# A change to a kernel

A Trainium2 kernel in Tile for eight cores. Each change is traced through the code before it is run; then its result is given, and at the end why.

## The inputs

From the reference program:

~~~python
D_MODEL = 1024
BATCH = 1
SEQ = 512
DEPTH = 1
D_MIX = D_MODEL
C_CONV = D_MIX // 2
C_POOL = D_MIX - C_CONV
CONV_HEADS = 8
CONV_WIDTH = 31
POOL_WINDOWS = (2, 4, 8, 16)
N_POOL_GROUPS = len(POOL_WINDOWS)
POOL_GROUP = C_POOL // N_POOL_GROUPS
D_IN = 2 * C_CONV + C_POOL
D_FF = ((8 * D_MODEL // 3 + 255) // 256) * 256
RMS_EPS = 1e-6
LN_EPS = 1e-5
DEPTH_2 = 2
CHUNK = 64
Q_BLOCK = 128
N_A_LAYERS = DEPTH_2 // 2
N_B_LAYERS = DEPTH_2 - N_A_LAYERS
HEAD_DIM = 64
FOX_HEADS = D_MODEL // HEAD_DIM
DIFF_HEADS = D_MODEL // (2 * HEAD_DIM)
DIFF_V_DIM = 2 * HEAD_DIM
D_FF_2 = 2816
CONV_WIDTH_2 = 3
ROPE_THETA = 10000.0
RMS_EPS_2 = 1e-5
DN_ALPHA = (2 * DEPTH_2) ** 0.25
DN_BETA = (8 * DEPTH_2) ** -0.25
_drawn_inputs = setup_float32
def setup_float32(seed=0):
    out = dict(first_inputs(seed))
    for name, value in second_inputs(seed + 1).items():
        if name != "x":
            out[name + "_2"] = value
    return out
def setup_float32(seed=0):
    import zlib
    import numpy as np
    out = dict(_drawn_inputs(seed))
    spreads = {}
    factors = {'b_in': 5.846, 'ln_b': 5.491, 'b_subln_g_2': 8.0, 'ffn_conv_b_2': 6.331}
    for name, (base, spread) in spreads.items():
        noise = np.random.default_rng([zlib.crc32(name.encode()), seed]).standard_normal(out[name].shape)
        drawn = base * np.exp(spread * noise) if base else spread * noise
        out[name] = __import__('jax').numpy.asarray(drawn.astype(out[name].dtype))
    for name, factor in factors.items():
        out[name] = (out[name] * factor).astype(out[name].dtype)
    return out
def setup_inputs():
    return {k: jnp.asarray(v).astype(jnp.bfloat16) for k, v in setup_float32(0).items()}
~~~

## The kernel

This version passes the check below. Parts that the changes do not touch are left out, as marked.

~~~python
import math
import ml_dtypes
import numpy as np
import concourse.bass as bass
from concourse import mybir
BF = mybir.dt.bfloat16
F32 = mybir.dt.float32
I32 = mybir.dt.int32
A = mybir.AluOpType
ACT = mybir.ActivationFunctionType
AX = mybir.AxisListType
GROUPS = [list(range(8))]
ALL = ("core_a", "core_b", "hbm")
ALPHA = 4 ** 0.25
LAM0 = 0.8 - 0.6 * math.exp(-0.3)
MAGIC = 0x5F3759DF
NEG = -1.0e30
FM = [(0, 128), (128, 128), (256, 96)]
def input_shard_spec():
    return {
# ... lines 21 to 25 left out
        "ffn_w_out_2": (None, ALL, None),
        "a_b_f_2": (None, ALL),
    }
def _const_pack():
    p = np.arange(128)
    ident = np.eye(128)
    perm = np.zeros((128, 128))
    perm[p ^ 32, p] = 1.0
    causal = np.where(p[None, :] <= p[:, None], 0.0, NEG)
    chunk = np.where(p[None, :] // 64 <= p[:, None] // 64, 0.0, NEG)
    ones_d = np.full((128, 128), 1.0 / 1024)
    ones_c = np.full((128, 128), 1.0 / 512)
# ... lines 38 to 65 stand in the diff
        ap = es.enter_context(tc.sbuf_pool(name="acts", bufs=1))
        sp = es.enter_context(tc.sbuf_pool(name="small", bufs=2))
        mixer = ExitStack()
        pm = es.enter_context(tc.psum_pool(name="pm", bufs=4))
        pt = es.enter_context(tc.psum_pool(name="pt", bufs=2))
        pst = es.enter_context(tc.psum_pool(name="pst", bufs=2))
# ... lines 72 to 92 stand in the diff
            ("sub", ins["b_subln_g_2"][0], 1),
        ]:
# ... lines 95 to 155 stand in the diff
            s[axis] = n
            return u.to_broadcast(s)
        def rsqrt(xv, n, parts=128):
            yi = sp.tile([128, n], I32, name="rs_y", tag=f"rs_y{n}")
            V.tensor_single_scalar(yi[:parts], xv.bitcast(I32), 1, op=A.logical_shift_right)
# ... lines 161 to 175 stand in the diff
            st = sp.tile([128, nch, 2, nt], BF, name="st", tag=f"st{nch}_{nt}")
            nc.scalar.activation(st[:, :, 0, :], src32, ACT.Square)
            if mean:
                V.tensor_copy(st[:, :, 1, :], src32)
            ps = pst.tile([128, 2, nt], F32, name="stp", tag="st")
            for c in range(nch):
                nc.tensor.matmul(ps[:, 0:k, :], ones, st[:, c, 0:k, :], start=(c == 0), stop=(c == nch - 1))
            return ps
        def norm(src32, nch, nt, ones, eps, g, b, out, mean):
            ps = stats(src32, nch, nt, ones, mean)
            var = sp.tile([128, nt], F32, name="var", tag=f"var{nt}")
            d = sp.tile([128, nch, nt], F32, name="nd", tag=f"nd{nch}_{nt}")
            if mean:
                m = sp.tile([128, nt], F32, name="mn", tag=f"mn{nt}")
                V.tensor_copy(m[:], ps[:, 1, :])
                m2 = sp.tile([128, nt], F32, name="m2", tag=f"m2{nt}")
                V.tensor_tensor(m2[:], m[:], m[:], A.mult)
                V.scalar_tensor_tensor(var[:], ps[:, 0, :], eps, m2[:], op0=A.add, op1=A.subtract)
                V.tensor_single_scalar(var[:], var[:], eps, op=A.max)
                rstd = rsqrt(var[:], nt)
                V.tensor_tensor(d[:], src32, bc(m[:], nch, 1), A.subtract)
                V.tensor_tensor(d[:], d[:], bc(g, nt), A.mult)
                V.tensor_tensor(d[:], d[:], bc(rstd, nch, 1), A.mult)
                V.tensor_tensor(out, d[:], bc(b, nt), A.add)
            else:
                V.tensor_single_scalar(var[:], ps[:, 0, :], eps, op=A.add)
                rstd = rsqrt(var[:], nt)
                V.tensor_tensor(d[:], src32, bc(g, nt), A.mult)
                V.tensor_tensor(out, d[:], bc(rstd, nch, 1), A.mult)
        def gather(src, h, name):
            dst = ap.tile([128, 8, 256], BF, name=f"G{h}", tag=f"G{h}")
            with tc.collective(replica_groups=GROUPS, shared_outs=[dst[:]], sems=1, stream=f"s{h}") as c:
                inc = c.remote_dma_broadcast_einops(dst[:], src, remote_sem=c.sems[0], repeat="R p f -> S p R f")
                c.wait_inc(c.sems[0], inc, acquire=[dst[:]])
            return dst
        def scatter(src, h):
            dst = ap.tile([128, 256], BF, name=f"R{h}", tag=f"R{h}")
            with tc.collective(replica_groups=GROUPS, shared_outs=[dst[:]], shared_ins=[src], sems=1, stream=f"s{h}") as c:
                inc = c.remote_dma_broadcast_einops(dst[:], src, remote_sem=c.sems[0], reduce="R p S f -> S p f", op=A.add)
                c.wait_inc(c.sems[0], inc, acquire=[dst[:]], acquire_for_writing=[src])
            return dst
        def project(h, w, rhs, ksizes):
            src = ap.tile([128, 8, 256], BF, name=f"src{h}", tag=f"src{h}")
            for d2 in range(4):
                po = pm.tile([128, 2, 256], F32, name="po", tag="mm")
                for j in range(2):
                    dm = d2 * 2 + j
                    for i, kn in enumerate(ksizes):
                        nc.tensor.matmul(po[:, j, :], w(i, kn, dm), rhs(i, kn), start=(i == 0), stop=(i == len(ksizes) - 1))
                for j in range(2):
                    dm = d2 * 2 + j
                    o = src[:, :, dm * 32:(dm + 1) * 32]
                    i_ = po[:, j, :].rearrange("p (s t) -> p s t", s=8)
                    if j == 0:
                        nc.scalar.copy(o, i_)
# ... lines 231 to 344 stand in the diff
                for j in range(2):
                    nc.tensor.transpose(tp[32 * q:32 * q + 32, j, :], yb[:, 2 * q + j, :], ident, tile_position=(0, 32 * q))
            fo = ap.tile([128, 256], BF, name=f"fo{h}", tag=f"fo{h}")
            V.tensor_copy(fo[:], tp[:].rearrange("p a b -> p (a b)"))
            og = gather(fo[:], h, "o")
# ... lines 350 to 354 left out
        def finish_rms(h, R, g):
            V.tensor_tensor(res[h][:], res[h][:], R[:].rearrange("p (c t) -> p c t", c=8), A.add)
            norm(res[h][:], 8, 32, ones_d, 1e-6, g, None, res[h][:], False)
            yb = ap.tile([128, 8, 32], BF, name=f"yb{h}", tag=f"yb{h}")
            nc.scalar.copy(yb[:], res[h][:])
            return gather(f2(yb[:]), h, "g")
        def finish_ln(h, R, g, b, last=False):
            V.scalar_tensor_tensor(f2(res[h][:]), f2(res[h][:]), ALPHA, R[:], op0=A.mult, op1=A.add)
            norm(res[h][:], 8, 32, ones_d, 1e-5, g, b, res[h][:], True)
            yb = ap.tile([128, 8, 32], BF, name=f"yb{h}", tag=f"yb{h}")
# ... lines 365 to 368 left out
        def ffn(i, h, Gh, conv=None):
            wg, wu, wd = ffn_w[i]
            hm = ap.tile([128, 3, 256], BF, name=f"hm{h}", tag=f"hm{h}")
            for m, (o, n) in enumerate(FM):
# ... lines 373 to 381 left out
                else:
                    U, cw = conv
                    t = sp.tile([128, 2, 256], F32, name="ct")
                    base = 2 + 256 * h
                    for j in range(2):
                        cw0 = lambda q: cw[:n, j * 12 + m * 4 + q:j * 12 + m * 4 + q + 1]
                        uu = U[:n, m, j, :]
                        nc.scalar.copy(uu[:, base:base + 256], pg[:n, j, :])
                        V.tensor_scalar(t[:n, j, :], uu[:, base:base + 256], cw0(2), cw0(3), op0=A.mult, op1=A.add)
                        V.scalar_tensor_tensor(t[:n, j, :], uu[:, base - 1:base + 255], cw0(1), t[:n, j, :], op0=A.mult, op1=A.add)
                        V.scalar_tensor_tensor(t[:n, j, :], uu[:, base - 2:base + 254], cw0(0), t[:n, j, :], op0=A.mult, op1=A.add)
                    nc.scalar.activation(s[:n], t[:n, 0, :], ACT.Silu)
                    V.tensor_tensor(hm[:n, m, :], s[:n], t[:n, 1, :], A.mult)
            return project(h, lambda i_, kn, dm: wd[:kn, i_, dm * 128:(dm + 1) * 128], lambda i_, kn: hm[:kn, i_, :], [n for _, n in FM])
        m0, m1, selc = cc_[:, 0:1], cc_[:, 1:2], cc_[:, 2:3]
        QA = [lp.tile([128, 512], BF, name=f"QA{i}") for i in range(2)]
        KA = [lp.tile([128, 512], BF, name=f"KA{i}") for i in range(2)]
        ones512 = lp.tile([128, 512], F32, name="ones512")
        V.memset(ones512[:], 1.0)
        V.tensor_scalar(QA[0][64:128, :], ones512[64:128, :], selc[64:128], None, op0=A.mult)
        V.tensor_scalar(QA[1][0:64, :], ones512[0:64, :], selc[0:64], None, op0=A.mult)
        wfx = lp.tile([128, 8, 128], BF, name="wfx")
        V.tensor_copy(wfx[:, :, 0:64], wf[:, :, 1:2].to_broadcast([128, 8, 64]))
        V.tensor_copy(wfx[:, :, 64:128], wf[:, :, 0:1].to_broadcast([128, 8, 64]))
        bff = wp.tile([128, 1], F32, name="bff")
        V.tensor_copy(bff[:], bfx[:])
        Vt = lp.tile([128, 4, 128], BF, name="Vt")
        Cc = lp.tile([128, 512], F32, name="Cc")
        def proj(w, Gh, tag="mm"):
            p = pm.tile([128, 256], F32, name="pj", tag=tag)
            for k in range(8):
                nc.tensor.matmul(p[:].rearrange("p (s t) -> p s t", s=8), w(k), act(Gh, k), start=(k == 0), stop=(k == 7))
            return p
        def vproj(w, Gh, dst, h):
            p = proj(lambda k: w[:, k, :], Gh)
            vt = sp.tile([128, 256], BF, name="vt")
            nc.scalar.copy(vt[:], p[:])
            tp = pt.tile([128, 256], BF, name="vtp", tag="pt")
            for tt in range(2):
                nc.tensor.transpose(tp[:, tt * 128:(tt + 1) * 128], vt[:, tt * 128:(tt + 1) * 128], ident)
            V.tensor_copy(dst[:, 2 * h:2 * h + 2, :], tp[:].rearrange("p (a b) -> p a b", a=2))
        def softmax_rows(lhsT, rhs, mask, qt):
            n = (qt + 1) * 128
            S = pm.tile([128, 512], F32, name="S", tag="mm")
# ... lines 426 to 443 left out
        def fox(h, Gh):
# ... lines 445 to 469 left out
            for qt in (2 * h, 2 * h + 1):
                O = sp.tile([128, 128], BF, name="O")
                po = pm.tile([128, 2, 64], F32, name="pO", tag="mm")
                for i in range(2):
                    Pm, l = softmax_rows(QA[i][:, qt * 128:(qt + 1) * 128], KA[i], causal, qt)
                    PT = transpose_rows(Pm, qt)
                    for kt in range(qt + 1):
                        nc.tensor.matmul(po[:, i, :], PT[:, kt * 128:(kt + 1) * 128], Vt[:, kt, i * 64:(i + 1) * 64], start=(kt == 0), stop=(kt == qt))
                    rl = sp.tile([128, 1], F32, name="rl")
                    V.reciprocal(rl[:], l[:])
                    V.tensor_scalar(O[:, i * 64:(i + 1) * 64], po[:, i, :], rl[:], None, op0=A.mult)
                tp = pt.tile([128, 128], BF, name="otp", tag="pt")
                nc.tensor.transpose(tp[:], O[:], ident)
                nc.scalar.copy(OT[:, (qt - 2 * h) * 128:(qt - 2 * h + 1) * 128], tp[:])
            return project(h, lambda i_, kn, dm: wao[:, dm * 128:(dm + 1) * 128], lambda i_, kn: OT[:], [128])
        crp = pt.tile([128, 48], BF, name="crp", tag="pt")
        nc.tensor.transpose(crp[:], crow[:], ident[0:48, 0:48])
        ccol = lp.tile([128, 48], F32, name="ccol")
        V.tensor_copy(ccol[:], crp[:])
        U = lp.tile([128, 3, 2, 514], BF, name="U")
        V.memset(U[:, :, :, 0:2], 0.0)
        lt = wp.tile([128, 2, 64], F32, name="lt")
        lv = lamt[:].rearrange("p (a b c) -> p a b c", a=2, b=2)
        V.tensor_tensor(lt[:], lv[:, :, 0, :], lv[:, :, 1, :], A.mult)
        ls = wp.tile([128, 2], F32, name="ls")
        V.tensor_reduce(ls[:], lt[:], axis=AX.X, op=A.add)
        nc.scalar.activation(ls[:], ls[:], ACT.Exp)
        nlam = wp.tile([128, 1], F32, name="nlam")
        V.scalar_tensor_tensor(nlam[:], ls[:, 1:2], -LAM0, ls[:, 0:1], op0=A.add, op1=A.subtract)
        subg = wp.tile([128, 1], F32, name="subg")
        V.tensor_single_scalar(subg[:], cv("sub", 1), 1.0 - LAM0, op=A.mult)
        QB = [lp.tile([128, 512], BF, name=f"QB{i}") for i in range(2)]
        KB = lp.tile([128, 512], BF, name="KB")
        V.memset(QB[0][64:128, :], 0.0)
        V.memset(QB[1][0:64, :], 0.0)
        Vb = lp.tile([128, 4, 128], BF, name="Vb")
        def rope(w, Gh, h, scale, outs_):
            hs = slice(h * 256, (h + 1) * 256)
            p = proj(w, Gh)
            raw = sp.tile([128, 256], BF, name="raw")
            nc.scalar.mul(raw[:], p[:], scale)
            ps = pm.tile([128, 256], F32, name="psw", tag="mm")
            nc.tensor.matmul(ps[:], perm, raw[:], start=True, stop=True)
            t1 = sp.tile([128, 256], F32, name="t1")
            V.scalar_tensor_tensor(t1[:], p[:], scale, trig[:, 0, hs], op0=A.mult, op1=A.mult)
            t2 = sp.tile([128, 256], F32, name="t2")
            V.tensor_tensor(t2[:], ps[:], trig[:, 1, hs], A.mult)
            for r, o in outs_:
                V.tensor_tensor(o[r, hs], t1[r], t2[r], A.add)
        def diff(h, Gh):
# ... lines 520 to 523 left out
            for qt in (2 * h, 2 * h + 1):
                n = (qt + 1) * 128
                pl = [softmax_rows(QB[i][:, qt * 128:(qt + 1) * 128], KB, chunkm, qt) for i in range(2)]
# ... lines 527 to 538 left out
                sq = sp.tile([128, 128], F32, name="osq")
                ss = sp.tile([128, 1], F32, name="oss")
                nc.scalar.activation(sq[:], po[:], ACT.Square, accum_out=ss[:])
                V.tensor_scalar(ss[:], ss[:], 1.0 / 128, 1e-5, op0=A.mult, op1=A.add)
                rr = rsqrt(ss[:], 1)
                O = sp.tile([128, 128], BF, name="O")
                V.tensor_scalar(O[:], po[:], rr, None, op0=A.mult)
                tp = pt.tile([128, 128], BF, name="otp", tag="pt")
                nc.tensor.transpose(tp[:], O[:], ident)
                nc.scalar.mul(OT[:, (qt - 2 * h) * 128:(qt - 2 * h + 1) * 128], tp[:], subg[:])
            return project(h, lambda i_, kn, dm: wbo[:, dm * 128:(dm + 1) * 128], lambda i_, kn: OT[:], [128])
        U2 = lp.tile([128, 3, 2, 514], BF, name="U2")
        V.memset(U2[:, :, :, 0:2], 0.0)
        def last(h, R):
            emit(h, finish_ln(h, R, cv("lfg", 8, 8), cv("lfb", 8, 8), last=True))
        stages = [
            (lambda h: ffn(0, h, G[h]), lambda h, R: finish_rms(h, R, cv("g_final", 8))),
            (lambda h: fox(h, G[h]), lambda h, R: finish_ln(h, R, cv("lag", 8), cv("lab", 8))),
            (lambda h: ffn(1, h, G[h], (U, ccol[:, 0:24])), lambda h, R: finish_ln(h, R, cv("lfg", 8), cv("lfb", 8))),
# ... lines 558 to 567 stand in the diff
                    G[1] = stages[i - 1][1](1, R1)
            R1 = R[1]
        stages[-1][1](1, R1)
~~~

## The check

Each version is built for the chip and then run in the instruction-level simulator with its race detector on. The run must end, and the outputs must be finite and agree with the reference within bounds. A version can fail by a data race, a semaphore race, a deadlock, NaN or inf, wrong values, a read of memory that it has not written, or a refusal by the build. The simulator fills memory that was never written with NaN and refuses most reads of bytes that still belong to an earlier tile. Tile gives a tile its slot at its first write; tiles of one tag take their slots in the order in which the code first writes them, while other ready work may be reordered; a deadlock over slots is found when the kernel is built.

## Change 1, to the kernel above

~~~diff
--- before.py
+++ after.py
@@ -38,28 +38,32 @@
     inv = 1.0 / (10000.0 ** (np.arange(0, 64, 2) / 64.0))
     ang = np.arange(512)[None, :] * inv[p % 32][:, None]
     sgn = np.where((p % 64) < 32, -1.0, 1.0)[:, None]
-    first = np.concatenate([ident, ones_d, ones_c], axis=1).astype(ml_dtypes.bfloat16)
+    rep = np.tile(np.eye(64), (2, 1))
+    first = np.concatenate([ident, ones_d, ones_c, rep], axis=1).astype(ml_dtypes.bfloat16)
     rest = np.concatenate([perm, causal, chunk], axis=1).astype(ml_dtypes.bfloat16)
     trig = np.stack([np.cos(ang), np.sin(ang) * sgn], axis=1).astype(np.float32)
     cols = np.zeros((128, 4), np.float32)
     cols[[0, 64], 0] = 1.0
     cols[[1, 65], 1] = 1.0
     cols[[0, 1, 64, 65], 2] = -1.0
-    pool = np.zeros((8, 257), np.float32)
+    pos = np.arange(512)
+    win = [2 << (c // 2) for c in range(8)]
+    cnt = np.stack([1.0 / np.minimum(pos + 1, w) for w in win]).astype(np.float32)
+    sel = np.zeros((8, 128, 8), np.float32)
     for c in range(8):
-        pos = np.concatenate([32 * c + np.arange(32), 256 + 32 * c + np.arange(32)])
-        pool[c, :256] = np.stack([1.0 / np.minimum(pos + 1, w) for w in (2, 4, 8, 16)]).reshape(-1)
-        pool[c, 256] = 0.0 if c == 0 else 1.0
-    return first, rest, trig, cols, pool
+        for j in range(8):
+            sel[c, :, j] = 2 * j + (p >= 64) < win[c]
+    return first, rest, trig, cols, cnt, sel.reshape(1024, 8)
 def kernel(tc, ins, outs):
     nc = tc.nc
     pid = nc.sync.partition_id()
-    first_np, rest_np, trig_np, cols_np, pool_np = _const_pack()
+    first_np, rest_np, trig_np, cols_np, cnt_np, sel_np = _const_pack()
     c_first = nc.inline_tensor(first_np, name="cfirst")
     c_rest = nc.inline_tensor(rest_np, name="crest")
     c_trig = nc.inline_tensor(trig_np, name="ctrig")
     c_cols = nc.inline_tensor(cols_np, name="ccols")
-    c_pool = nc.inline_tensor(pool_np, name="cpool")
+    c_cnt = nc.inline_tensor(cnt_np, name="ccnt")
+    c_sel = nc.inline_tensor(sel_np, name="csel")
     from contextlib import ExitStack
     with ExitStack() as es:
         wp = es.enter_context(tc.sbuf_pool(name="weights", bufs=1))
@@ -72,21 +76,45 @@
         xp = mixer.enter_context(tc.sbuf_pool(name="mixer", bufs=1))
         ld = nc.sync.dma_start
         x = ins["x"][0]
-        xin = xp.tile([128, 1024], BF, name="xin")
-        prev = (pid + 7) % 8
-        cf = wp.tile([128, 3, 128], BF, name="cf")
-        nc.scalar.dma_start(out=cf[:], in_=c_first[:, :].rearrange("p (a b) -> p a b", a=3))
-        ident, ones_d, ones_c = cf[:, 0, :], cf[:, 1, :], cf[:, 2, :]
-        ld(out=xin[0:32, :], in_=x[bass.ds(prev * 32, 32), :])
-        ld(out=xin[32:64, :], in_=x[bass.ds(pid * 32, 32), :])
-        ld(out=xin[64:96, :], in_=x[bass.ds(pid * 32 + 224, 32), :])
-        ld(out=xin[96:128, :], in_=x[bass.ds(pid * 32 + 256, 32), :])
+        ldq = nc.scalar.dma_start
+        xin = xp.tile([128, 4, 1024], BF, name="xin")
+        for t in range(2):
+            ldq(out=xin[:, t, :], in_=x[t * 128:(t + 1) * 128, :])
+        cf = wp.tile([128, 448], BF, name="cf")
+        ldq(out=cf[:], in_=c_first[:, :])
+        ident, ones_d, ones_c, rep = cf[:, 0:128], cf[:, 128:256], cf[0:64, 256:320], cf[:, 384:448]
+        w_in = xp.tile([128, 8, 3, 64], BF, name="w_in")
+        for i in range(3):
+            ld(out=w_in[:, :, i, :], in_=ins["w_in"][0].rearrange("(k p) n -> p k n", p=128)[:, :, bass.ds(pid * 64 + 512 * i, 64)])
+        rowa = xp.tile([64, 128], BF, name="rowa")
+        V = nc.vector
+        V.memset(rowa[:], 0.0)
+        ldq(out=rowa[0:8, :], in_=ins["g_mix"][0].rearrange("(a p) -> a p", p=128))
+        wdw = ins["w_dw"][0]
+        wd2 = wdw[0:30, :].rearrange("(j two) c -> j two c", two=2)
+        for two in range(2):
+            ld(out=rowa[8:23, two * 64:two * 64 + 64], in_=wd2[:, two, bass.ds(pid * 64, 64)])
+        ld(out=rowa[23:24, 0:64], in_=wdw[30:31, bass.ds(pid * 64, 64)])
+        bi = ins["b_in"][0].rearrange("(s a p) -> a s p", s=3, a=8)
+        for two in range(2):
+            ld(out=rowa[24:27, two * 64:two * 64 + 64], in_=bi[bass.ds(pid, 1)].rearrange("o s p -> (o s) p"))
+        ld(out=rowa[27:28, 0:64], in_=ins["b_dw"][0].rearrange("(a p) -> a p", p=64)[bass.ds(pid, 1)])
+        sel = xp.tile([128, 8], F32, name="sel")
+        ld(out=sel[:], in_=c_sel[bass.ds(pid * 128, 128), :])
+        for t in range(2, 4):
+            ldq(out=xin[:, t, :], in_=x[t * 128:(t + 1) * 128, :])
+        icnt = xp.tile([128, 512], F32, name="icnt")
+        ld(out=icnt[64:128, :], in_=c_cnt[bass.ds(pid, 1), :].broadcast_to([64, 512]))
+        xo = xp.tile([64, 1024], BF, name="xo")
+        for h in range(2):
+            ld(out=xo[h * 32:h * 32 + 32, :], in_=x[bass.ds(pid * 32 + h * 256, 32), :])
+        for r, name in ((28, "ln_g"), (36, "ln_b")):
+            nc.gpsimd.dma_start(out=rowa[r:r + 8, 0:64], in_=ins[name][0].rearrange("(a p) -> a p", p=64))
+        nc.gpsimd.dma_start(out=rowa[44:48, :], in_=ins["s_pool"][0].rearrange("(a p) -> a p", p=128))
         rows = wp.tile([128, 128], BF, name="rows")
         ROW = {}
         nrow = 0
         for name, src, n in [
-            ("g_mix", ins["g_mix"][0], 8), ("b_in", ins["b_in"][0], 12), ("b_dw", ins["b_dw"][0], 4),
-            ("ln_g", ins["ln_g"][0], 4), ("ln_b", ins["ln_b"][0], 4), ("s_pool", ins["s_pool"][0], 4),
             ("g_ffn", ins["g_ffn"][0], 8), ("g_final", ins["g_final"][:], 8),
             ("lag", ins["ln_attn_g_2"][:, :].rearrange("a b -> (a b)"), 16), ("lab", ins["ln_attn_b_2"][:, :].rearrange("a b -> (a b)"), 16),
             ("lfg", ins["ln_ffn_g_2"][:, :].rearrange("a b -> (a b)"), 16), ("lfb", ins["ln_ffn_b_2"][:, :].rearrange("a b -> (a b)"), 16),
@@ -95,61 +123,61 @@
             nc.gpsimd.dma_start(out=rows[nrow:nrow + n, :], in_=src.rearrange("(a p) -> a p", p=128))
             ROW[name] = nrow
             nrow += n
-        wdr = xp.tile([124, 128], BF, name="wdr")
-        nc.scalar.dma_start(out=wdr[:], in_=ins["w_dw"][0].rearrange("k (c p) -> (k c) p", p=128))
-        w_in = xp.tile([128, 8, 1536], BF, name="w_in")
-        for k in range(8):
-            ld(out=w_in[:, k, :], in_=ins["w_in"][0][k * 128:(k + 1) * 128, :])
-        plt = wp.tile([128, 257], F32, name="plt")
-        ld(out=plt[:], in_=c_pool[bass.ds(pid, 1), :].partition_broadcast(128) if False else c_pool[bass.ds(pid, 1), :].broadcast_to([128, 257]))
-        w_pool = xp.tile([128, 4, 128], BF, name="w_pool")
-        ld(out=w_pool[:], in_=ins["w_pool"][0].rearrange("g a b -> a g b"))
-        w_out = xp.tile([128, 8, 1024], BF, name="w_out")
-        for k in range(0, 8, 2):
-            ld(out=w_out[:, k:k + 2, :], in_=ins["w_out"][0][k * 128:(k + 2) * 128, :].rearrange("(k p) n -> p k n", p=128))
-        def load_ffn(i, gsrc, usrc, dsrc, pl):
-            wg = pl.tile([128, 8, 352], BF, name=f"wg{i}")
-            wu = pl.tile([128, 8, 352], BF, name=f"wu{i}")
-            wd = pl.tile([128, 3, 1024], BF, name=f"wd{i}")
-            ld(out=wg[:], in_=gsrc)
-            ld(out=wu[:], in_=usrc)
+        wo_c = xp.tile([64, 8, 1024], BF, name="wo_c")
+        ld(out=wo_c[:], in_=ins["w_out"][0][0:512, :].rearrange("(r q) n -> q r n", q=64))
+        w_pool = xp.tile([128, 8, 128], BF, name="w_pool")
+        ld(out=w_pool[64:128], in_=ins["w_pool"][0].rearrange("g a b -> (g a) b").rearrange("(r q) b -> q r b", q=64))
+        wo_p = xp.tile([128, 4, 1024], BF, name="wo_p")
+        ld(out=wo_p[:], in_=ins["w_out"][0][512:1024, :].rearrange("(k p) n -> p k n", p=128))
+        def gate(*tiles):
+            for t in tiles:
+                nc.gpsimd.memset(t, 0.0)
+        def alloc_ffn(i, pl):
+            return (pl.tile([128, 8, 352], BF, name=f"wg{i}"), pl.tile([128, 8, 352], BF, name=f"wu{i}"),
+                    pl.tile([128, 3, 1024], BF, name=f"wd{i}"))
+        def load_gu(w, src, half=None):
+            gate(w[0:1, 0, 0:1])
+            ld(out=w[:], in_=src)
+        def load_down(wd, dsrc):
+            gate(wd[0:1, 0, 0:1], wd[0:1, 2, 0:1])
             ld(out=wd[:, 0:2, :], in_=dsrc[0:256, :].rearrange("(k p) n -> p k n", p=128))
             ld(out=wd[0:96, 2, :], in_=dsrc[256:352, :])
-            return wg, wu, wd
         kp = lambda t: t.rearrange("(k p) n -> p k n", p=128)
-        ffn_w = [load_ffn(0, kp(ins["w_gate"][0]), kp(ins["w_up"][0]), ins["w_down"][0], wp)]
+        fwi = ins["ffn_w_in_2"]
+        def gusrc(l, part):
+            return kp(fwi[l])[:, :, bass.ds(pid * 352 + 2816 * part, 352)]
+        ffn_w = [alloc_ffn(0, wp)]
         awi = kp(ins["a_w_in_2"][0])
         wq = wp.tile([128, 8, 128], BF, name="wq")
         wk = wp.tile([128, 8, 128], BF, name="wk")
         wv = wp.tile([128, 8, 128], BF, name="wv")
         wf = wp.tile([128, 8, 2], BF, name="wf")
-        ld(out=wq[:], in_=awi[:, :, bass.ds(pid * 128, 128)])
-        ld(out=wk[:], in_=awi[:, :, bass.ds(pid * 128 + 1024, 128)])
-        ld(out=wv[:], in_=awi[:, :, bass.ds(pid * 128 + 2048, 128)])
-        ld(out=wf[:], in_=awi[:, :, bass.ds(pid * 2 + 3072, 2)])
         bfx = wp.tile([128, 1], BF, name="bfx")
-        ld(out=bfx[0:64, :], in_=ins["a_b_f_2"][0:1, 1:2].broadcast_to([64, 1]))
-        ld(out=bfx[64:128, :], in_=ins["a_b_f_2"][0:1, 0:1].broadcast_to([64, 1]))
         cr = wp.tile([128, 3, 128], BF, name="cr")
-        ld(out=cr[:], in_=c_rest[:, :].rearrange("p (a b) -> p a b", a=3))
         perm, causal, chunkm = cr[:, 0, :], cr[:, 1, :], cr[:, 2, :]
         cc_ = wp.tile([128, 4], F32, name="cc_")
-        ld(out=cc_[:], in_=c_cols[:, :])
         wao = wp.tile([128, 1024], BF, name="wao")
-        ld(out=wao[:], in_=ins["a_w_out_2"][0])
         crow = wp.tile([48, 128], BF, name="crow")
         nc.vector.memset(crow[:], 0.0)
-        fwi = ins["ffn_w_in_2"]
-        def load_ffn2(l, pl):
-            return load_ffn(l + 1, kp(fwi[l])[:, :, bass.ds(pid * 352, 352)],
-                            kp(fwi[l])[:, :, bass.ds(pid * 352 + 2816, 352)], ins["ffn_w_out_2"][l], pl)
-        for l in range(2):
-            for part in range(2):
-                for m, (o, n) in enumerate(FM):
-                    r = l * 24 + part * 12 + m * 4
-                    ld(out=crow[r:r + 3, 0:n], in_=ins["ffn_conv_w_2"][l][:, bass.ds(pid * 352 + part * 2816 + o, n)])
-                    ld(out=crow[r + 3:r + 4, 0:n], in_=ins["ffn_conv_b_2"][l:l + 1, bass.ds(pid * 352 + part * 2816 + o, n)])
-        V = nc.vector
+        def load_fox():
+            gate(wq[0:1, 0, 0:1])
+            ld(out=wq[:], in_=awi[:, :, bass.ds(pid * 128, 128)])
+            ld(out=wk[:], in_=awi[:, :, bass.ds(pid * 128 + 1024, 128)])
+            ld(out=wv[:], in_=awi[:, :, bass.ds(pid * 128 + 2048, 128)])
+            ld(out=wao[:], in_=ins["a_w_out_2"][0])
+        def load_misc():
+            ld(out=wf[:], in_=awi[:, :, bass.ds(pid * 2 + 3072, 2)])
+            ld(out=bfx[0:64, :], in_=ins["a_b_f_2"][0:1, 1:2].broadcast_to([64, 1]))
+            ld(out=bfx[64:128, :], in_=ins["a_b_f_2"][0:1, 0:1].broadcast_to([64, 1]))
+            ld(out=cr[:], in_=c_rest[:, :].rearrange("p (a b) -> p a b", a=3))
+            ld(out=cc_[:], in_=c_cols[:, :])
+        def load_crow():
+            for l in range(2):
+                for part in range(2):
+                    for m, (o, n) in enumerate(FM):
+                        r = l * 24 + part * 12 + m * 4
+                        ld(out=crow[r:r + 3, 0:n], in_=ins["ffn_conv_w_2"][l][:, bass.ds(pid * 352 + part * 2816 + o, n)])
+                        ld(out=crow[r + 3:r + 4, 0:n], in_=ins["ffn_conv_b_2"][l:l + 1, bass.ds(pid * 352 + part * 2816 + o, n)])
         def bc(t, n, axis=2):
             u = t.unsqueeze(axis)
             s = list(u.shape)
@@ -161,15 +189,12 @@
             V.tensor_scalar(yi[:parts], yi[:parts], -1.0, float(MAGIC), op0=A.mult, op1=A.add)
             y = yi[:parts].bitcast(F32)
             t = sp.tile([128, n], F32, name="rs_t", tag=f"rs_t{n}")
-            for _ in range(3):
+            for _ in range(2):
                 V.tensor_tensor(t[:parts], y, y, A.mult)
                 V.scalar_tensor_tensor(t[:parts], t[:parts], -0.5, xv, op0=A.mult, op1=A.mult)
                 V.scalar_tensor_tensor(y, t[:parts], 1.5, y, op0=A.add, op1=A.mult)
             return y
-        colp = pt.tile([128, 128], BF, name="colp", tag="pt")
-        nc.tensor.transpose(colp[:, 0:nrow], rows[0:nrow, :], ident[0:nrow, 0:nrow])
         col = wp.tile([128, nrow], F32, name="col")
-        V.tensor_copy(col[:], colp[:, 0:nrow])
         cv = lambda name, n, off=0: col[:, ROW[name] + off:ROW[name] + off + n]
         def stats(src32, nch, nt, ones, mean):
             k = 2 if mean else 1
@@ -231,114 +256,163 @@
                     else:
                         V.tensor_copy(o, i_)
             return scatter(src[:], h)
-        xT = xp.tile([128, 8, 128], BF, name="xT")
-        xg = xp.tile([128, 8, 128], BF, name="xg")
-        xsq = xp.tile([128, 8, 128], BF, name="xsq")
-        for q in range(2):
-            tp = pt.tile([128, 4, 128], BF, name="xtp", tag="pt")
-            for j in range(4):
-                k = q * 4 + j
-                nc.tensor.transpose(tp[:, j, :], xin[:, k * 128:(k + 1) * 128], ident)
-            V.tensor_tensor(xg[:, q * 4:q * 4 + 4, :], tp[:], bc(cv("g_mix", 4, q * 4), 128), A.mult)
-            nc.scalar.activation(xsq[:, q * 4:q * 4 + 4, :], tp[:], ACT.Square)
-            nc.scalar.copy(xT[:, q * 4:q * 4 + 4, :], tp[:])
-        ms = pst.tile([128, 128], F32, name="ms", tag="st")
-        for k in range(8):
-            nc.tensor.matmul(ms[:], ones_d, xsq[:, k, :], start=(k == 0), stop=(k == 7))
-        xv = xp.tile([128, 128], F32, name="xv")
-        V.tensor_single_scalar(xv[:], ms[:], 1e-6, op=A.add)
-        xr = rsqrt(xv[:], 128)
-        wdp = pt.tile([128, 124], BF, name="wdp", tag="pt")
-        nc.tensor.transpose(wdp[:], wdr[:], ident[0:124, 0:124])
-        wdt = xp.tile([128, 31, 4], F32, name="wdt")
-        V.tensor_single_scalar(wdt[:].rearrange("p a b -> p (a b)"), wdp[:], 0.5, op=A.mult)
-        diag = [xp.tile([128, 31, 128], BF, name=f"diag{ct}") for ct in range(4)]
-        for ct in range(4):
-            wb = bc(wdt[:, :, ct], 128)
-            if ct < 2:
-                nc.gpsimd.affine_select(out=diag[ct][:], in_=wb, pattern=[[0, 31], [1, 128]],
-                                        compare_op=A.is_equal, fill=0.0, base=0, channel_multiplier=-1)
-            else:
-                V.tensor_tensor(diag[ct][:], bc(ident, 31, 1), wb, A.mult)
-        zp = [pm.tile([128, 4, 128], F32, name=f"z{i}", tag="mm") for i in range(3)]
-        for k in range(8):
-            for i in range(3):
-                for m in range(4):
-                    c0 = i * 512 + m * 128
-                    nc.tensor.matmul(zp[i][:, m, :], w_in[:, k, c0:c0 + 128], xg[:, k, :], start=(k == 0 and m == 0), stop=(k == 7 and m == 3))
-        zs = [xp.tile([128, 4, 128], F32, name=f"zs{i}") for i in range(3)]
-        for i in (1, 0, 2):
-            V.tensor_tensor(zs[i][:], zp[i][:], bc(xr, 4, 1), A.mult)
-            V.tensor_tensor(zs[i][:], zs[i][:], bc(cv("b_in", 4, i * 4), 128), A.add)
-        flag = plt[:, 256:257]
-        u = xp.tile([128, 4, 2, 64], BF, name="u")
-        uf = u[:].rearrange("p c s t -> p (c s t)")
         f2 = lambda t: t.rearrange("p a b -> p (a b)")
-        nc.scalar.activation(zs[1][:], zs[1][:], ACT.Tanh, scale=0.5)
-        V.scalar_tensor_tensor(uf, f2(zs[1][:]), 1.0, f2(zs[0][:]), op0=A.add, op1=A.mult)
-        V.tensor_scalar(u[:, :, 0, 0:32], u[:, :, 0, 0:32], flag, None, op0=A.mult)
-        vp = pm.tile([128, 4, 64], F32, name="vp", tag="mm")
-        for ct in range(4):
-            for k in range(31):
-                nc.tensor.matmul(vp[:, ct, :].rearrange("p (s t) -> p s t", s=2), diag[ct][:, k, :],
-                                 u[:, ct, :, 2 + k:34 + k], start=(k == 0), stop=(k == 30))
-        v32 = xp.tile([128, 4, 64], F32, name="v32")
-        V.tensor_tensor(v32[:], vp[:], bc(cv("b_dw", 4), 64), A.add)
-        vn = xp.tile([128, 4, 64], F32, name="vn")
-        yT = xp.tile([128, 8, 64], BF, name="yT")
-        norm(v32[:], 4, 64, ones_c, 1e-5, cv("ln_g", 4), cv("ln_b", 4), vn[:], True)
-        nc.scalar.activation(yT[:, 0:4, :], vn[:], ACT.Silu)
-        P = nc.gpsimd
-        pz = zs[2][:].rearrange("p g (s t) -> p g s t", s=2)
-        P.tensor_scalar(pz[:, :, 0, 0:32], pz[:, :, 0, 0:32], flag, None, op0=A.mult)
-        cur = pz
-        y4 = wp.tile([128, 4, 64], BF, name="y4")
-        icnt = plt[:, 0:256].rearrange("p (g s t) -> p g s t", g=4, s=2)
-        for g in range(4):
-            w = 1 << g
-            nxt = wp.tile([128, 4, 2, 64], F32, name=f"ws{g}")
-            lo = 2 * w - 1
-            for gg in range(g, 4):
-                P.tensor_tensor(nxt[:, gg, :, lo:64], cur[:, gg, :, lo:64], cur[:, gg, :, lo - w:64 - w], A.add)
-            cur = nxt
-            t = wp.tile([128, 2, 32], F32, name=f"wy{g}")
-            P.tensor_tensor(t[:], cur[:, g, :, 32:64], icnt[:, g], A.mult)
-            P.tensor_tensor(y4[:, g, :].rearrange("p (s t) -> p s t", s=2), t[:], pz[:, g, :, 32:64], A.subtract)
-        pp = pm.tile([128, 4, 64], F32, name="pp", tag="mm")
-        for g in range(4):
-            nc.tensor.matmul(pp[:, g, :], w_pool[:, g, :], y4[:, g, :], start=True, stop=True)
-        V.tensor_tensor(yT[:, 4:8, :], pp[:], bc(cv("s_pool", 4), 64), A.mult)
-        hp = pm.tile([128, 8, 64], F32, name="hp", tag="mm")
-        for dm in range(8):
-            for k in range(8):
-                nc.tensor.matmul(hp[:, dm, :], w_out[:, k, dm * 128:(dm + 1) * 128], yT[:, k, :], start=(k == 0), stop=(k == 7))
+        act1 = nc.scalar.activation
+        cap = pt.tile([128, 48], BF, name="cap", tag="pt")
+        nc.tensor.transpose(cap[:], rowa[0:48, :], ident[0:48, 0:48])
+        ca = xp.tile([128, 48], F32, name="ca")
+        V.tensor_copy(ca[:], cap[:])
+        hb = xp.tile([128, 1], F32, name="hb")
+        V.tensor_single_scalar(hb[:], ca[:, 25:26], 0.5, op=A.mult)
+        tap = xp.tile([128, 16], F32, name="tap")
+        V.tensor_single_scalar(tap[:], ca[:, 8:24], 0.5, op=A.mult)
+        Wz = xp.tile([128, 8, 3, 2, 64], BF, name="Wz")
+        for two in range(2):
+            (V if two == 0 else nc.gpsimd).tensor_tensor(
+                Wz[:, :, :, two, :].rearrange("p k s c -> p k s c"), w_in[:],
+                ca[:, 0:8].unsqueeze(2).unsqueeze(3).to_broadcast([128, 8, 3, 64]), A.mult)
+        Dc = xp.tile([128, 16, 64], BF, name="Dc")
+        V.tensor_tensor(Dc[:], bc(rep, 16, 1), bc(tap[:], 64), A.mult)
+        Dp = xp.tile([128, 8, 64], BF, name="Dp")
+        nc.gpsimd.tensor_tensor(Dp[:], bc(rep, 8, 1), bc(sel[:], 64), A.mult)
+        xT = xp.tile([128, 8, 512], BF, name="xT")
+        CU = xp.tile([128, 544], BF, name="CU")
+        PU = xp.tile([128, 544], BF, name="PU")
+        nc.gpsimd.memset(CU[:, 0:30], 0.0)
+        nc.gpsimd.memset(PU[:, 0:17], 0.0)
+        M = [xp.tile([128, 8, 32], BF, name=f"M{h}") for h in range(2)]
+        def load_x(h):
+            ss = xp.tile([128, 2], F32, name=f"xss{h}")
+            sq = xp.tile([128, 1024], BF, name="xsq", tag="xsq")
+            for i in range(2):
+                act1(sq[:], xin[:, 2 * h + i, :], ACT.Square, accum_out=ss[:, i:i + 1])
+            V.tensor_scalar(ss[:], ss[:], 1.0 / 1024, 1e-6, op0=A.mult, op1=A.add)
+            r = rsqrt(ss[:], 2)
+            for i in range(2):
+                t = 2 * h + i
+                V.tensor_scalar(xin[:, t, :], xin[:, t, :], r[:, i:i + 1], None, op0=A.mult)
+                tp = pt.tile([128, 8, 128], BF, name="xtp", tag="pt")
+                for k in range(8):
+                    nc.tensor.transpose(tp[:, k, :], xin[:, t, k * 128:(k + 1) * 128], ident)
+                V.tensor_copy(xT[:, 0:4, t * 128:(t + 1) * 128], tp[:, 0:4, :])
+                nc.scalar.copy(xT[:, 4:8, t * 128:(t + 1) * 128], tp[:, 4:8, :])
+        def zconv(h):
+            hs = slice(h * 256, (h + 1) * 256)
+            zp = pm.tile([128, 2, 256], F32, name="zag", tag="mm")
+            zq = pm.tile([128, 256], F32, name="zpp", tag="mm")
+            for i, o in ((1, zp[:, 1, :]), (0, zp[:, 0, :]), (2, zq[:])):
+                for k in range(8):
+                    nc.tensor.matmul(o, Wz[:, k, i].rearrange("p a b -> p (a b)"), xT[:, k, hs], start=(k == 0), stop=(k == 7))
+            th = xp.tile([128, 256], F32, name="th", tag="th")
+            act1(th[:], zp[:, 1, :], ACT.Tanh, scale=0.5, bias=hb[:])
+            ab = xp.tile([128, 256], F32, name="ab", tag="ab")
+            act1(ab[:], zp[:, 0, :], ACT.Identity, bias=ca[:, 24:25])
+            c = h * 256
+            V.scalar_tensor_tensor(CU[0:64, c + 30:c + 286], th[0:64], 1.0, ab[0:64], op0=A.add, op1=A.mult)
+            V.scalar_tensor_tensor(CU[64:128, c + 29:c + 285], th[64:128], 1.0, ab[64:128], op0=A.add, op1=A.mult)
+            act1(PU[0:64, c + 16:c + 272], zq[0:64], ACT.Identity, bias=ca[0:64, 26:27])
+            act1(PU[64:128, c + 17:c + 273], zq[64:128], ACT.Identity, bias=ca[64:128, 26:27])
+            vp = pm.tile([128, 2, 256], F32, name="vp", tag="mm")
+            for j in range(15):
+                nc.tensor.matmul(vp[0:64, 0, :], Dc[:, j, :], CU[:, c + 2 * j:c + 2 * j + 256], start=(j == 0), stop=False)
+            nc.tensor.matmul(vp[0:64, 0, :], Dc[0:64, 15, :], CU[0:64, c + 30:c + 286], start=False, stop=True)
+            for j in range(8):
+                nc.tensor.matmul(vp[64:128, 1, :], Dp[:, j, :], PU[:, c + 16 - 2 * j:c + 272 - 2 * j], start=(j == 0), stop=(j == 7),
+                                 tile_position=(0, 64))
+            mx = xp.tile([128, 8, 32], BF, name=f"mx{h}")
+            act1(f2(mx[0:64]), vp[0:64, 0, :], ACT.Identity, bias=ca[0:64, 27:28])
+            yp = xp.tile([128, 256], F32, name="yp", tag="yp")
+            V.tensor_tensor(yp[64:128], vp[64:128, 1, :], icnt[64:128, hs], A.mult)
+            V.tensor_tensor(f2(mx[64:128]), yp[64:128], PU[64:128, c + 17:c + 273], A.subtract)
+            with tc.collective(replica_groups=GROUPS, shared_outs=[M[h][:]], sems=1, stream=f"s{h}") as c_:
+                inc = c_.remote_dma_broadcast_einops(M[h][:], mx[:], remote_sem=c_.sems[0], rearrange="R p S f -> S p R f")
+                c_.wait_inc(c_.sems[0], inc, acquire=[M[h][:]])
+        def mixout(h):
+            pp = pm.tile([128, 4, 32], F32, name="pp", tag="mm")
+            for g in range(4):
+                for i in range(2):
+                    nc.tensor.matmul(pp[:, g, :], w_pool[64:128, 2 * g + i, :], M[h][64:128, 2 * g + i, :], start=(i == 0), stop=(i == 1))
+            yq = xp.tile([128, 4, 32], BF, name="yq", tag="yq")
+            V.tensor_tensor(yq[:], pp[:], bc(ca[:, 44:48], 32), A.mult)
+            Mc = M[h][0:64]
+            sq = xp.tile([64, 8, 32], BF, name="msq", tag="msq")
+            act1(sq[:], Mc, ACT.Square)
+            ps = pst.tile([64, 2, 32], F32, name="mst", tag="st")
+            for i, t in enumerate((Mc, sq[:])):
+                for r in range(8):
+                    nc.tensor.matmul(ps[:, i, :], ones_c, t[:, r, :], start=(r == 0), stop=(r == 7))
+            m = xp.tile([64, 32], F32, name="mm_", tag="mm_")
+            V.tensor_copy(m[:], ps[:, 0, :])
+            m2 = xp.tile([64, 32], F32, name="mm2", tag="mm2")
+            V.tensor_tensor(m2[:], m[:], m[:], A.mult)
+            var = xp.tile([64, 32], F32, name="mvar", tag="mvar")
+            V.scalar_tensor_tensor(var[:], ps[:, 1, :], 1e-5, m2[:], op0=A.add, op1=A.subtract)
+            V.tensor_single_scalar(var[:], var[:], 1e-5, op=A.max)
+            d = xp.tile([64, 8, 32], F32, name="md", tag="md")
+            V.tensor_tensor(d[:], Mc, bc(m[:], 8, 1), A.subtract)
+            V.tensor_tensor(d[:], d[:], bc(ca[0:64, 28:36], 32), A.mult)
+            rstd = rsqrt(var[:], 32, 64)
+            V.tensor_tensor(d[:], d[:], bc(rstd, 8, 1), A.mult)
+            V.tensor_tensor(d[:], d[:], bc(ca[0:64, 36:44], 32), A.add)
+            yc = xp.tile([64, 8, 32], BF, name="yc", tag="yc")
+            act1(yc[:], d[:], ACT.Silu)
+            hp = pm.tile([128, 8, 32], F32, name="hp", tag="mm")
+            for k in range(4):
+                for dm in range(8):
+                    nc.tensor.matmul(hp[:, dm, :], wo_p[:, k, dm * 128:(dm + 1) * 128], yq[:, k, :], start=(k == 0 and dm == 0), stop=False)
+            for dm in range(8):
+                for r in range(8):
+                    nc.tensor.matmul(hp[:, dm, :], wo_c[:, r, dm * 128:(dm + 1) * 128], yc[:, r, :], start=False, stop=(r == 7 and dm == 7))
+            V.tensor_tensor(res[h][:], hp[:], resx[:, :, h * 32:(h + 1) * 32], A.add)
+            yb = ap.tile([128, 8, 32], BF, name=f"yb{h}", tag=f"yb{h}")
+            norm(res[h][:], 8, 32, ones_d, 1e-6, cv("g_ffn", 8), None, yb[:], False)
+            return gather(f2(yb[:]), h, "g")
         res = [wp.tile([128, 8, 32], F32, name=f"res{h}") for h in range(2)]
         G = [None, None]
-        for h in range(2):
-            V.tensor_tensor(res[h][:], hp[:, :, h * 32:(h + 1) * 32], xT[:, :, h * 64 + 32:h * 64 + 64], A.add)
-            yb = ap.tile([128, 8, 32], BF, name=f"yb{h}", tag=f"yb{h}")
-            norm(res[h][:], 8, 32, ones_d, 1e-6, cv("g_ffn", 8), None, yb[:], False)
-            G[h] = gather(f2(yb[:]), h, "g")
+        load_x(0)
+        load_x(1)
+        zconv(0)
+        load_gu(ffn_w[0][0], kp(ins["w_gate"][0]))
+        zconv(1)
+        load_gu(ffn_w[0][1], kp(ins["w_up"][0]))
+        load_down(ffn_w[0][2], ins["w_down"][0])
+        load_misc()
+        xop = pt.tile([128, 8, 64], BF, name="xop", tag="pt")
+        for k in range(8):
+            nc.tensor.transpose(xop[:, k, :], xo[:, k * 128:(k + 1) * 128], ident[0:64, 0:64])
+        resx = xp.tile([128, 8, 64], BF, name="resx")
+        nc.scalar.copy(resx[:], xop[:])
+        colp = pt.tile([128, 128], BF, name="colp", tag="pt")
+        nc.tensor.transpose(colp[:, 0:nrow], rows[0:nrow, :], ident[0:nrow, 0:nrow])
+        V.tensor_copy(col[:], colp[:, 0:nrow])
+        G[0] = mixout(0)
+        load_fox()
+        G[1] = mixout(1)
+        load_crow()
         mixer.close()
         lp = es.enter_context(tc.sbuf_pool(name="late", bufs=1))
-        ffn_w.append(load_ffn2(0, lp))
+        ffn_w.append(alloc_ffn(1, lp))
+        ffn_w.append(alloc_ffn(2, lp))
         bq = kp(ins["b_w_q_2"][0])
         kvw = kp(ins["kv_w_2"][:, :])
         wq2 = lp.tile([128, 8, 2, 64], BF, name="wq2")
         wk2 = lp.tile([128, 8, 2, 64], BF, name="wk2")
         wv2 = lp.tile([128, 8, 128], BF, name="wv2")
-        for i in range(2):
-            ld(out=wk2[:, :, i, :], in_=kvw[:, :, bass.ds(pid * 64 + 512 * i, 64)])
-        ld(out=wv2[:], in_=kvw[:, :, bass.ds(pid * 128 + 1024, 128)])
-        for i in range(2):
-            ld(out=wq2[:, :, i, :], in_=bq[:, :, bass.ds(pid * 64 + 512 * i, 64)])
         trig = lp.tile([128, 2, 512], F32, name="trig")
-        ld(out=trig[:], in_=c_trig[:, :, :])
         lamt = lp.tile([128, 256], BF, name="lamt")
-        ld(out=lamt[:], in_=ins["b_lambda_2"][:, :, :].rearrange("a b c -> a (b c)").broadcast_to([128, 256]))
         wbo = lp.tile([128, 1024], BF, name="wbo")
-        ld(out=wbo[:], in_=ins["b_w_out_2"][0])
-        ffn_w.append(load_ffn2(1, lp))
+        def load_diff():
+            gate(wk2[0:1, 0, 0, 0:1], wv2[0:1, 0, 0:1], wq2[0:1, 0, 0, 0:1])
+            for i in range(2):
+                ld(out=wk2[:, :, i, :], in_=kvw[:, :, bass.ds(pid * 64 + 512 * i, 64)])
+            ld(out=wv2[:], in_=kvw[:, :, bass.ds(pid * 128 + 1024, 128)])
+            for i in range(2):
+                ld(out=wq2[:, :, i, :], in_=bq[:, :, bass.ds(pid * 64 + 512 * i, 64)])
+        def load_diff2():
+            gate(trig[0:1, 0, 0:1], wbo[0:1, 0:1])
+            ld(out=trig[:], in_=c_trig[:, :, :])
+            ld(out=lamt[:], in_=ins["b_lambda_2"][:, :, :].rearrange("a b c -> a (b c)").broadcast_to([128, 256]))
+            ld(out=wbo[:], in_=ins["b_w_out_2"][0])
         def emit(h, yb):
             tp = pt.tile([128, 2, 128], BF, name="fin", tag="pt")
             for q in range(4):
@@ -558,10 +632,22 @@
             (lambda h: diff(h, G[h]), lambda h, R: finish_ln(h, R, cv("lag", 8, 8), cv("lab", 8, 8))),
             (lambda h: ffn(2, h, G[h], (U2, ccol[:, 24:48])), last),
         ]
+        loads_after = {
+            (0, 0): (lambda: load_gu(ffn_w[1][0], gusrc(0, 0)),),
+            (0, 1): (lambda: load_gu(ffn_w[1][1], gusrc(0, 1)),),
+            (1, 0): (lambda: load_down(ffn_w[1][2], ins["ffn_w_out_2"][0]),),
+            (1, 1): (load_diff,),
+            (2, 0): (load_diff2,),
+            (2, 1): (lambda: load_gu(ffn_w[2][0], gusrc(1, 0)),),
+            (3, 0): (lambda: load_gu(ffn_w[2][1], gusrc(1, 1)),),
+            (3, 1): (lambda: load_down(ffn_w[2][2], ins["ffn_w_out_2"][1]),),
+        }
         R = [None, None]
         for i, (compute, fin) in enumerate(stages):
             for h in range(2):
                 R[h] = compute(h)
+                for f in loads_after.get((i, h), ()):
+                    f()
                 if h == 1:
                     G[0] = fin(0, R[0])
                 elif i > 0:
~~~

### Trace

1. The hunks in order, without judgement.
 - Hunk 1, `_const_pack`: `rep` is appended to `first` (448 columns), and `pool` is replaced by `cnt` [8,512] and `sel` [1024,8].
 - Hunk 2, loads: `xin` becomes [128,4,1024] and `cf` [128,448]; `w_in`, `rowa`, `sel`, `icnt` and `xo` are new or resized; six names leave `rows`.
 - Hunk 3: `wo_c`, `w_pool`, `wo_p`. Weight loads move into functions (`load_gu`, `load_down`, `load_fox`, `load_misc`, `load_crow`) with `gate` memsets.
 - Hunk 4: `rsqrt` runs two rounds and the `col` copy moves.
 - Hunk 5: the mixer is rewritten (`load_x`, `zconv`, `mixout`, tiles `CU`, `PU`, `M`, tags `mm`, `pt`, `st`). The `late` loads move into `load_diff` and `load_diff2`.
 - Hunk 6: `loads_after` calls loaders from the stage loop.

2. Constants. `rep` is [128,64], so 3·128+64 = 448 matches `cf`. `ones_c` is `cf[0:64, 256:320]`, value 1/512; `mixout` sums 64 partitions over 8 values of `r`, which is 512 terms. This agrees.

3. `rowa`. Rows 0–7 hold `g_mix`, 8–22 hold tap pairs, 23 tap 30, 24–26 `b_in`, 27 `b_dw`, 28–35 `ln_g`, 36–43 `ln_b`, 44–47 `s_pool`. `V.memset(rowa[:], 0.0)` comes first, so the right half of row 23 is zero and rows 27–43 hold no unwritten bytes. The transpose takes rows 0–47 and `ca` has 48 columns. Every DMA that uses `pid` is issued through `ld`, the sync queue that made `pid`. Closed.

4. Convolution. Is `CU` shifted rightly? The lower half holds u[i-30] at column i, the upper half u[i-29]. Trip j=0, h=0: lower gives w[0]·u[t-30], upper w[1]·u[t-29]. Trip j=7: w[14]·u[t-16] and w[15]·u[t-15]. Trip j=14: w[28]·u[t-2] and w[29]·u[t-1]; the last matmul adds w[30]·u[t] from 64 rows. The highest upper column read is c+283, and columns through c+284 are written. For h=1 the first column is 256, written by h=0. The memset of columns 0–29 is traced before the write that starts at column 29. It holds.

5. Pooling. `PU` lower holds z[i-16], upper z[i-17]. Trip j reads z[t-2j] and z[t-2j-1], and `sel` keeps lags below `win[c]`. The lowest column is 16-14 = 2, inside `PU[:, 0:17]`, which is zeroed. Core c has 64 channels and group c//2. `icnt` is written and read only on partitions 64–127. Correct.

6. PSUM. Pools are 4+2+2 = 8 banks as before. `xtp` is 8·128·2 = 2048 bytes, one bank. In `vp` the two groups occupy quadrants 0–1 and 2–3. The Trainium skill's PSUM page states that the zero region is the bank times the quadrants written, so the `start` of the second group leaves the first alone. In `hp` only the first matmul has `start`; its 128 output partitions clear the whole bank's bits, so each other `dm` overwrites at k=0 and adds afterwards. In `pp` and `mst` each group finishes before the next starts. Closed.

7. Exchange. `mx` is [p, S, f] with S the 32-token block, and `"R p S f -> S p R f"` gives each core its own tokens with R as channel block. `wo_c` uses rows r·64+q and `w_pool` r = 2g+i, matching. The residual `resx[:, :, h*32:...]` comes from `xo` rows h·32, tokens `pid * 32 + h * 256`. How the einops call treats `mx` without `shared_ins` rests on the builder; `gather` has the same form, but that proves nothing for `rearrange`. Left open.

8. `rows` now carries 8+8+4·16+1 = 81 rows, and `col` is filled before `mixout` reads `cv("g_ffn", 8)`. Two Newton rounds leave a relative error of some 5e-6, far under bf16 rounding. Closed.

9. The moved loads. For each one: is the load traced before the first read of its tile?
 - `wf`, `bfx`, `cr`, `cc_`: `load_misc()` runs before `mixout(0)`; `wfx`, `bff` and `QA` are built later. Good.
 - `wq`, `wk`, `wv`, `wao`: `load_fox()` is before stage 1. Good.
 - `crow`: memset, then `load_crow()`, then the `crp` transpose. Good.
 - `ffn_w[1]`: loaded at (0,0), (0,1), (1,0); used in stage 2. `ffn_w[2]`: loaded at (2,1), (3,0), (3,1); used in stage 4. Good.
 - `wk2`, `wv2`, `wq2`: at (1,1); `trig`, `wbo`: at (2,0); used in stage 3. Good.
 - `lamt`: its only DMA is now `ld(out=lamt[:], ...)` inside `load_diff2`, called from `(2, 0): (load_diff2,)`.

10. Following `lamt`. Its reader is setup code, not a stage body: `lv = lamt[:].rearrange(...)` and `V.tensor_tensor(lt[:], lv[:, :, 0, :], lv[:, :, 1, :], A.mult)`. These lines stand between `U` and `nlam`, outside any `def`. They lie between hunk 5 (ending at `def emit`) and hunk 6, so they are unchanged. Trace order is therefore: `lamt = lp.tile(...)`, `def load_diff2`, the read of `lv`, then the `stages` list, then the loop. `load_diff2` first runs in the loop at i=2, h=0.

11. Could another write precede the read? `gate(trig[0:1, 0, 0:1], wbo[0:1, 0:1])` does not name `lamt`, and it is in the same function anyway. Before the change the DMA followed the `tile()` call at once. Could the scheduler move the later DMA ahead? Dependencies follow the traced accesses: a read followed by a write is write-after-read, which keeps the DMA after the read. The tile has no slot at the read, since a slot comes with the first write. The suspicion is confirmed: all 256 columns of `lamt` are read with nothing written, on every core and every schedule.

12. Remaining places. Gate memsets touch one element and the full DMA follows as a write after it; mixer tiles are not named after `mixer.close()` in the printed lines. Nothing further is found there. A left-out line using the removed `P` cannot be judged.

13. Weighing. The open point about the exchange is only possible; the `lamt` read before its only write is certain. If the build let it through, `nlam` would be formed from NaN or stale bytes, but the read itself is met first. The forecast is a read of memory that was never written.

Verdict before the run: it reads memory that it has not written, or goes out of bounds (chance of passing: 4 in 100).

### Result

The version read memory that it had not written, or went out of bounds.

~~~text
concourse.bass_interp.WorkerFailure: Worker process crashed during simulation: 1 (exit code 1), 3 (exit code 1), 4 (exit code 1), 5 (exit code 1), 6 (exit code 1), 7 (exit code 1), 8 (exit code 1)
Worker 1 raised RuntimeError: Attempt to read data for sbuf tensor lamt_853 (id: 102) accessed memory that's potentially conflicting with
- Wz_183 (line 269, id: 33)
(The other workers' errors are in this exception's `raised`, and on stderr.)
~~~

## Trying a fix

Steps 10 and 11 found this fault. `lamt_853` in worker 1's message is the tile they follow, and `Wz_183` is the mixer tile whose bytes lie there. The repair must supply `lamt`'s DMA before the `lt` product; directly after its `tile()` call suffices, leaving the other loads delayed.

~~~diff
--- before.py
+++ after.py
@@ -401,4 +401,5 @@
         trig = lp.tile([128, 2, 512], F32, name="trig")
         lamt = lp.tile([128, 256], BF, name="lamt")
+        ld(out=lamt[:], in_=ins["b_lambda_2"][:, :, :].rearrange("a b c -> a (b c)").broadcast_to([128, 256]))
         wbo = lp.tile([128, 1024], BF, name="wbo")
         def load_diff():
@@ -412,5 +413,4 @@
             gate(trig[0:1, 0, 0:1], wbo[0:1, 0:1])
             ld(out=trig[:], in_=c_trig[:, :, :])
-            ld(out=lamt[:], in_=ins["b_lambda_2"][:, :, :].rearrange("a b c -> a (b c)").broadcast_to([128, 256]))
             ld(out=wbo[:], in_=ins["b_w_out_2"][0])
         def emit(h, yb):
~~~

The DMA writes all 256 columns of `lamt` in 128 partitions before `lt` reads them, and its first write waits for the last use of `Wz`. No tile or byte is added. `trig` and `wbo` are first read in stage 3, after `load_diff2`. What remains is a hidden second fault, such as the `rearrange` exchange of `mx` or a left-out line; most of the mixer already ran, so a pass is likely. Chance of passing: 82 in 100.

The patched version passed the check.

The pass confirms that `lamt`'s missing early write was the fault and that no second one stopped the check; the patched version was not run on a chip. The patch cures the order with the same DMA. It gives up the deferral of this one load, which now stands before the stage loop; `trig` and `wbo` stay deferred.

## Why change 1 failed

The deciding rule is that dependencies follow the order in which the code makes its accesses: a write placed after a read can only be held behind it. That most reads of bytes still belonging to an earlier tile are refused comes from the stated check. Before the change, the DMA directly after the `tile()` call protected these lines.

By the code a chip would be harmed too (not run): `nlam` would be computed from leftover bytes instead of `b_lambda_2`.

The trace in hindsight. The forecast was right; steps 9 to 11 decided it and hold. Step 2's 512 terms, step 4's columns and step 8's 81 rows recount correctly.

Step 11's "nothing written" is exact for `lamt` as a tile; the bytes there were a mixer tile's, the alternative that step 13 named as stale. The error came from the simulator, so the build let the read through, which step 13 left conditional.

Step 7's open point on `rearrange` rests on the builder. The patched version leaves the exchange as it was and passed, so the check accepts it, which settles nothing for a chip. Step 12 left unprinted uses of `P` open; the patched version built and ran without defining `P` in the printed lines, so none stood in the way.

To carry over. When a load is moved into a function that is called later, search for every read of its tile, setup arithmetic outside the stage bodies included, and check that the call precedes it in code order.
